# A change to a kernel

A Trainium2 kernel in raw Bass. Each change is traced through the code before it is run; then its result is given, and at the end why.

## The inputs

From the reference program:

~~~python
D_MODEL = 1024
BATCH = 1
SEQ = 256
DEPTH = 1
PLE_DIM = 256
GDN_HEADS = 4
GDN_DK = 128
GDN_DV = 128
CONV_WIDTH = 4
MLSTM_HEADS = 4
MLSTM_DQK = 64
MLSTM_DV = 128
CHUNK = 64
D_FF = -(-(8 * D_MODEL) // (3 * 256)) * 256
GDN_QK = GDN_HEADS * GDN_DK
GDN_V = GDN_HEADS * GDN_DV
ML_QK = MLSTM_HEADS * MLSTM_DQK
ML_V = MLSTM_HEADS * MLSTM_DV
IN_SIZES = (GDN_QK, GDN_QK, GDN_V, GDN_V, GDN_HEADS, GDN_HEADS,
            ML_QK, ML_QK, ML_V, ML_V, MLSTM_HEADS, MLSTM_HEADS,
            D_MODEL, D_MODEL)
IN_WIDTH = 2 * GDN_QK + 2 * GDN_V + 2 * GDN_HEADS + 2 * ML_QK + 2 * ML_V + 2 * MLSTM_HEADS + 2 * D_MODEL
CONV_CH = 2 * GDN_QK + GDN_V
NORM_EPS = 1e-6
DEPTH_2 = 2
N_MIXERS = 2
D_RNN = 128 * round(4 * D_MODEL / (3 * 128))
LRU_BLOCKS = 16
LRU_BLOCK = D_RNN // LRU_BLOCKS
LRU_C = 8.0
FOX_HEADS = 16
FOX_HEAD_DIM = D_MODEL // FOX_HEADS
QUERY_BLOCK = 128
PEER_HEADS = 8
PEER_KEYS = 128
PEER_EXPERTS = PEER_KEYS * PEER_KEYS
PEER_TOPK = 16
def setup_inputs(seed=0):
    out = dict(first_inputs(seed))
    for name, value in second_inputs(seed + 1).items():
        if name != "x":
            out[name + "_2"] = value
    return out
def setup_inputs(seed=0):
    import zlib
    import numpy as np
    out = dict(_drawn_inputs(seed))
    spreads = {}
    factors = {'gdn_norm': 2.963,
     'ml_i_bias': 64.0,
     'ml_norm': 3.13,
     'g_ple': 5.319,
     'l0_mix_norm_g_2': 3.135,
     'l0_lru_conv_b_2': 2.8,
     'l0_lru_ra_b_2': 8.0,
     'l0_lru_ri_b_2': 8.0,
     'l0_ffn_norm_g_2': 3.676,
     'l0_ffn_mod_b_2': 4.596,
     'l1_mix_norm_g_2': 8.0,
     'l1_mix_mod_b_2': 7.51,
     'l1_fox_q_norm_g_2': 8.0,
     'l1_fox_k_norm_g_2': 8.0,
     'l1_ffn_norm_g_2': 4.329,
     'l1_ffn_mod_b_2': 5.663}
    for name, (base, spread) in spreads.items():
        noise = np.random.default_rng([zlib.crc32(name.encode()), seed]).standard_normal(out[name].shape)
        drawn = base * np.exp(spread * noise) if base else spread * noise
        out[name] = __import__('jax').numpy.asarray(drawn.astype(out[name].dtype))
    for name, factor in factors.items():
        out[name] = (out[name] * factor).astype(out[name].dtype)
    return out
~~~

## The kernel

This version passes the check below. Parts that the changes do not touch are left out, as marked.

~~~python
from contextlib import ExitStack
import numpy as np
import concourse.bass as bass
from concourse import mybir
F32 = mybir.dt.float32
F32R = mybir.dt.float32r
U32 = mybir.dt.uint32
ACT = mybir.ActivationFunctionType
ALU = mybir.AluOpType
AX = mybir.AxisListType
P = 128
T = 256
TT = T // P
D = 1024
KD = D // P
EPS = 1e-6
BIG = 1e30
LOWEST = -3e38
RAW = 4
# ... lines 20 to 25 stand in the diff
FF = 2816
FFG = FF // P
BLK = 88
NBLK = 16
FH = 16
FE = 64
PH = 8
TOPK = 16
KEYS = 128
LEVELS = 7
MODS = 4
STREAM = [
# ... lines 38 to 43 left out
    ("peer0_q", 16, 1024, P, True), ("peer0_keys", 2, 1024, P, False), ("peer0_experts", 2 * KEYS, 1024, P, True),
    ("fox_qk", 16, 1024, P, True), ("fox_v", 8, 1024, P, True), ("fox_og", 8, 1024, P, True),
    ("fox_out", 8, 1024, P, True),
    ("peer1_q", 16, 1024, P, True), ("peer1_keys", 2, 1024, P, False), ("peer1_experts", 2 * KEYS, 1024, P, True),
]
DOWN = (8, 8, 6)
TILE0 = {}
CUT0 = {}
# ... lines 52 to 54 left out
    TILE0[_name] = _n
    _n += _count
    if _cut:
        CUT0[_name] = _q
# ... lines 59 to 63 left out
    elif _name in ("mod", "ple", "peer0_keys", "peer1_keys"):
# ... lines 65 to 91 left out
class Steps:
    def __init__(self, eng, sem, own):
        self.eng, self.sem, self.own, self.count, self.last = eng, sem, own, {}, None
    def did(self, ins, name=None):
        if isinstance(name, tuple):
            self.last = name
        else:
            name = name or self.own
            self.count[name] = self.count.get(name, 0) + 1
            self.last = (name, self.count[name])
        ins.then_inc(self.sem(self.last[0]), 1)
    def settle(self):
        self.eng.wait_ge(self.sem(self.last[0]), self.last[1])
# ... lines 105 to 114 left out
def count_outs():
# ... lines 116 to 141 left out
    for layer in range(2):
        stage(f"norm{5 + 2 * layer}", 1)
        stage(f"peer{layer}_q", 16)
        stage(f"peer{layer}_scores", 8)
        stage(f"peer{layer}_turn", TT)
        stage(f"peer{layer}_place", T // 4)
        if layer == 0:
# ... lines 149 to 154 left out
            for kind, h in fox_order():
                if kind != "values":
# ... lines 157 to 159 left out
OUT0 = count_outs()
def lru_out_of(kind, j):
    base = OUT0["lru"]
    if kind in ("x", "g"):
        return base + (2 * j if j == 0 else 2 + 4 * (j - 1)) + (kind == "g")
    return base + (4 * j + 4 if j < NBLK - 1 else 4 * NBLK - 2) + (kind == "ri")
USED0, _n = {}, 0
for _name, _count in (("mv", 2), ("mod", 24 * MODS), ("ffn_down", 2 * KD), ("lru_out", KD), ("peer0_experts", KEYS),
                      ("fox_v", 4), ("peer1_experts", KEYS)):
# ... lines 169 to 179 stand in the diff
        return ("hidden_ready", KEYS * int(name[4]) + s + 1) if kind == "u" else ("tiles_used", USED0[name] + s + 1)
    if name == "mod":
        return "tiles_used", USED0[name] + i + 1
    if name in ("mv", "fox_v"):
        return ("tiles_used", USED0[name] + i // 2 + 1) if i % 2 == 0 else ("outs", OUT0[name] + i + 1)
    if name == "ffn_down":
        m, part_ = i // 3, i % 3
        return ("tiles_used", USED0[name] + 2 * m + part_ + 1) if part_ < 2 else ("outs", OUT0[name] + m + 1)
    if name == "lru_out":
        return ("tiles_used", USED0[name] + i // 2 + 1) if i % 2 == 0 else ("outs", OUT0[name] + i // 2 + 1)
    if name == "lru_in":
        return "outs", lru_out_of("xg"[i % 2], i // 2) + 1
    if name.endswith("keys"):
        return "outs", OUT0[name.replace("keys", "scores")] + 6 + 2 * i
    per_tile = {"branch_a": 2, "branch_b": 2, "ple": 4}.get(name, 1)
    return "outs", OUT0[name] + per_tile * (i + 1)
# ... lines 196 to 200 left out
TILES = [(name, i) for name, count, _, _, _ in STREAM for i in range(count)]
CUTS = [(name, i) for name, count, _, _, cut in STREAM if cut for i in range(count)]
def raw_free(n):
    name, i = TILES[n]
    return ("low_done", CUT0[name] + i + 1) if name in CUT0 else tile_used(name, i)
def cut_free(q):
    return tile_used(*CUTS[q])
def build(nc, streams, xT, pT, consts, vecs, small_w, fox_f_w, lru_gate_w, out):
    with ExitStack() as ctx:
        sem = Signals(nc, ctx)
        def sb(name, shape, dt=F32):
            return ctx.enter_context(nc.sbuf_tensor(name, shape, dt))
        ring = sb("ring", [P, RAW, SLOT])
        high = sb("high", [P, CUT, SLOT], F32R)
        low = sb("low", [P, CUT, SLOT], F32R)
        x = sb("x", [P, KD, T])
        hs = sb("hs", [P, 2, KD, T], F32R)
        wts = sb("wts", [P, 3, 2, T], F32R)
# ... lines 219 to 228 left out
        routeT = sb("routeT", [P, 3, T])
        tiny = sb("tiny", [P, 512])
        with nc.sbuf_tensor("work", [P, KEYS * T], F32) as work:
            pass
        parts_ = ctx.enter_context(nc.sbuf_tensor("parts", [P, 2 * FFG * T], F32R))
        mm = ctx.enter_context(nc.psum_tensor("mm", [P, BANKS, 512], F32))
        ms = ctx.enter_context(nc.psum_tensor("ms", [P, 4, 512], F32))
        def cst(name):
            a_, b_ = CONST0[name]
# ... lines 238 to 243 left out
        ident, upper, ones, heads64, iota = cst("ident"), cst("upper"), cst("ones"), cst("heads"), cst("iota")
        free = [0]
        def area(n, at=None):
            a = free[0] if at is None else at
            free[0] = a + n
            assert free[0] <= KEYS * T
            return work[:, a:a + n]
# ... lines 251 to 276 left out
        X = area(8 * P).rearrange("p (j t) -> p j t", j=8)
# ... lines 278 to 314 left out
        fo = area(KD * T).rearrange("p (j t) -> p j t", j=KD)
        fsq = area(2 * KD * T)
        fd = area(TT * FH * P).rearrange("p (j c t) -> p j c t", j=FH, c=TT)
        fL = area(3 * 384).rearrange("p (j t) -> p j t", j=3)
        fP = area(3 * 384).rearrange("p (j t) -> p j t", j=3)
        fPT = area(3 * 384).rearrange("p (j t) -> p j t", j=3)
# ... lines 321 to 327 stand in the diff
        cand2 = area(PH * 256).rearrange("p (j n) -> p j n", j=PH)
        hot = area(PH * 256)
        hot2 = area(PH * 256)
        top = area(2 * PH * 16).rearrange("p (s j k) -> p j s k", j=PH, s=2)
        topi_flat = area(2 * PH * 16).bitcast(U32)
        topi = topi_flat.rearrange("p (s j k) -> p j s k", j=PH, s=2)
        topf_flat = area(2 * PH * 16)
        topf = topf_flat.rearrange("p (s j k) -> p j s k", j=PH, s=2)
        best = area(PH * 16).rearrange("p (j k) -> p j k", j=PH)
# ... lines 337 to 344 stand in the diff
        placed = work[:, :].rearrange("p (e t) -> p e t", e=KEYS)
        mix = scratch[:, 0:3 * T].rearrange("p (j t) -> p j t", j=3)
        hf = scratch[:, :].rearrange("p (j t) -> p j t", j=KD)
        onehot = scratch[:, :].rearrange("p (b s i n) -> p b s i n", b=2, s=2, i=4)
        def col(a, n):
            return tiny[:, a:a + n]
# ... lines 351 to 383 left out
        def tile_ready(eng, n):
            eng.wait_ge(sem(f"slot{n % RAW}_loaded"), 16 * (n // RAW + 1))
        def out_ready(eng, n):
            eng.wait_ge(sem("outs"), n + 1)
        def out_taken(eng, n):
            eng.wait_ge(sem(f"bank{n % BANKS}_taken"), n // BANKS + 1)
        def taken(n):
            return f"bank{n % BANKS}_taken", n // BANKS + 1
        block = ctx.enter_context(nc.Block())
        @block.sync
        def _(sp_):
# ... lines 395 to 400 left out
            for name, count, width, parts__, cut in STREAM:
                base, src = TILE0[name], streams[name]
                def load(n, which):
                    w = which.shape[-1]
                    sp_.dma_start(ring[0:parts__, n % RAW, 0:w], which).then_inc(sem(f"slot{n % RAW}_loaded"), 16)
                def load_one(i):
                    if base + i >= RAW:
                        what, value = raw_free(base + i - RAW)
                        sp_.wait_ge(sem(what), value)
                    if name == "ffn_down":
                        m, a_ = i // 3, i % 3 * SLOT
# ... lines 412 to 420 left out
                what, value = raw_free(base)
                with sp_.Fori(1, count // RAW) as r:
                    for j in range(RAW):
                        sp_.wait_ge(sem(what), r * RAW + (value + j - RAW))
# ... lines 425 to 429 left out
        def _(pe):
# ... lines 431 to 436 left out
            def slot(n):
                tile_ready(pe, n)
                return ring[:, n % RAW, :]
            def parts_of(name, i, width=SLOT):
                q = CUT0[name] + i
                pe.wait_ge(sem("high_done"), q + 1)
                return q, high[:, q % CUT, 0:width], low[:, q % CUT, 0:width]
            def low_ready(q):
                pe.wait_ge(sem("low_done"), q + 1)
# ... lines 446 to 457 left out
            def group(dst, pairs, first=True):
                for i, (a, b) in enumerate(pairs):
                    ins = pe.matmul(dst, a, b, start=first and i == 0, stop=i == len(pairs) - 1,
                                    skip_group_check=True)
# ... lines 462 to 482 left out
            def dense_tokens(stage, pairs):
                for p_ in range(pairs):
                    for half in range(2):
# ... lines 486 to 495 left out
                        if half == 0:
                            ins_.then_inc(sem("tiles_used"), 1)
# ... lines 498 to 503 left out
            def mods(count):
                for _ in range(2 * count):
# ... lines 506 to 513 left out
                    group(mm[:, MOD_BANK, i:i + 1], [(w[:, k * P:(k + 1) * P], csilu[:, k:k + 1]) for k in range(KD)]) \
                        .then_inc(sem("tiles_used"), 1)
# ... lines 516 to 619 left out
            for i in range(4):
                dst = ms[:, i // 2, (i % 2) * T:(i % 2) * T + P]
                pe.matmul(dst, vn[0][:, i, :], attnT[:, 2 * i, :], start=True, stop=True, skip_group_check=True)
                dst = ms[:, i // 2, (i % 2) * T + P:(i % 2) * T + 2 * P]
# ... lines 624 to 639 left out
            for i in range(4):
                a, o = i // 2, 64 * (i % 2)
                pe.matmul(ms[:, i, 0:P], mq[o:o + 64, a, 0:P], mk[o:o + 64, a, 0:P], start=True, stop=True,
                          skip_group_check=True)
                ins = pe.matmul(ms[:, i, P:3 * P], mq[o:o + 64, a, P:2 * P], mk[o:o + 64, a, :], start=True, stop=True,
                                skip_group_check=True)
# ... lines 646 to 658 left out
            for i in range(4):
                dst = ms[:, i // 2, (i % 2) * T:(i % 2 + 1) * T]
                pe.matmul(dst, mv[:, 0, i * P:(i + 1) * P], ST[:, i, 0:2 * P], start=i % 2 == 0, stop=False,
                          skip_group_check=True)
# ... lines 663 to 687 left out
            for m in range(KD):
                dst = bank(OUT0["ffn_down"] + m)[:, 0:T]
                k0 = 0
                for i, rows in enumerate(DOWN):
# ... lines 692 to 694 left out
                    S.did(ins, "outs") if i == len(DOWN) - 1 else ins.then_inc(sem("tiles_used"), 1)
# ... lines 696 to 714 left out
            for j in range(NBLK):
                for b, kind in enumerate(("x", "g")):
                    q, wh, wl = parts_of("lru_in", 2 * j + b)
                    ws = [(wh[:, k * BLK:(k + 1) * BLK], wl[:, k * BLK:(k + 1) * BLK]) for k in range(KD)]
                    S.did(three_passes(bank(lru_out_of(kind, j))[0:BLK, 0:T], q, ws, hgroups), "outs")
# ... lines 720 to 723 left out
            for m in range(KD):
                dst = bank(OUT0["lru_out"] + m)[:, 0:T]
                for half in range(2):
# ... lines 727 to 729 left out
                    ins = three_passes(dst, q, ws, acts, first=half == 0, last=half == 1)
                    S.did(ins, "outs") if half == 1 else ins.then_inc(sem("tiles_used"), 1)
            def experts(L):
                norm(5 + 2 * L, True)
                h_ready(5 + 2 * L)
                dense(f"peer{L}_q", 16)
                w = [slot(TILE0[f"peer{L}_keys"] + i) for i in range(2)]
                out_taken(pe, OUT0[f"peer{L}_q"] + 15)
                for c in range(TT):
                    for g in range(4):
                        n = OUT0[f"peer{L}_scores"] + 4 * c + g
                        dst = bank(n)
                        for j in range(4 * g, 4 * g + 4):
                            ins = pe.matmul(dst[:, (j % 4) * P:(j % 4 + 1) * P], eq[:, j, c * P:(c + 1) * P],
# ... lines 744 to 749 stand in the diff
                    for s in range(3):
                        ins = pe.transpose(dst[:, s * P:(s + 1) * P], route[:, c, s, :], ident)
                    S.did(ins, "outs")
# ... lines 753 to 759 stand in the diff
                    ins.then_inc(sem("outs"), 1)
                with pe.Fori(0, T // 16) as r:
                    for j in range(4):
# ... lines 763 to 805 stand in the diff
            n = OUT0["fox_small"]
            pe.wait_ge(sem("wfox_loaded"), 16)
            S.did(token_gates(bank(n), wfox), "outs")
            n += 1
            pe.wait_ge(sem("fox_logf"), 1)
            dst = bank(n)
            group(dst[:, 0:16], [(upper, ffs[:, 0, :])])
            ins = group(dst[:, 16:32], [(upper, ffs[:, 1, :]), (ones, ffs[:, 0, :])])
            S.did(ins, "outs")
# ... lines 815 to 817 left out
            for j in range(8):
                n = OUT0["fox_squares"] + j
                pe.wait_ge(sem("fox_sq"), j // 4 + 1)
                S.did(pe.matmul(bank(n), heads64, fsq[:, j * 512:(j + 1) * 512], start=True, stop=True), "outs")
            pe.wait_ge(sem("fox_diag"), 1)
            pe.wait_ge(sem("fox_normal"), 2)
            for kind, hd in fox_order():
                a, o = hd // 2, 64 * (hd % 2)
                if kind == "scores":
                    dst = bank(OUT0[f"fox_scores{hd}"])
                    group(dst[:, 0:P], [(fq3[o:o + 64, a, 0:P], fk3[o:o + 64, a, 0:P]), (ones, fd[:, hd, 0, :])])
                    ins = group(dst[:, P:3 * P], [(fq3[o:o + 64, a, P:2 * P], fk3[o:o + 64, a, :]),
                                                  (ones, fd[:, hd, :, :].rearrange("p c t -> p (c t)"))])
                    S.did(ins, "outs")
                elif kind == "turn":
                    dst = bank(OUT0[f"fox_turn{hd}"])
# ... lines 834 to 837 left out
                else:
# ... lines 839 to 841 left out
                    dst = ms[o:o + 64, a % 4, 0:T]
                    pe.matmul(dst, fv[:, 0, hd * FE:(hd + 1) * FE], fPT[:, hd % 3, 0:2 * P], start=True, stop=False,
                              skip_group_check=True)
# ... lines 845 to 850 left out
        def _(act):
# ... lines 852 to 874 left out
            def ahead(stage, t, more=CUT - 1):
                end = min(CUT0[stage] + t + more, RUN_END[stage])
                while cuts_made[0] <= end:
# ... lines 878 to 881 left out
                    if q >= CUT:
                        what, value = cut_free(q - CUT)
                        act.wait_ge(sem(what), value)
                    rows, width = tile_shape(name, i)
                    act.activation(high[0:rows, q % CUT, 0:width], ring[0:rows, n_ % RAW, 0:width], ACT.Copy) \
                        .then_inc(sem("high_done"), 1)
                    cuts_made[0] += 1
            def evacuate(n, dst, func=ACT.Copy, m=P, width=T):
                out_ready(act, n)
                src = mm[0:m, n % BANKS, 0:width]
                if len(dst.shape) == 3:
                    src = src.rearrange("p (j n) -> p j n", n=P)
# ... lines 894 to 992 left out
            def lru_act(j):
                n = lru_out_of("ra", j)
                out_ready(act, n)
                S.did(act.activation(lr[0:BLK, j, :], mm[0:BLK, n % BANKS, 0:T], ACT.Sigmoid,
                                     bias=v("ra_b", j, j + 1, BLK)), taken(n))
                n = lru_out_of("ri", j)
                out_ready(act, n)
                S.did(act.activation(li[0:BLK, j, :], mm[0:BLK, n % BANKS, 0:T], ACT.Sigmoid,
                                     bias=v("ri_b", j, j + 1, BLK)), taken(n))
                out_taken(act, lru_out_of("ra", j))
                S.did(act.activation(lt[0:BLK, j, :], lr[0:BLK, j, :], ACT.Tanh,
                                     scale=lruc[0:BLK, 5, j:j + 1]), "lru_tanh")
# ... lines 1005 to 1015 left out
            out_taken(act, lru_out_of("g", NBLK - 1))
            S.did(act.activation(lg[0:BLK], lg[0:BLK], ACT.Gelu), "lru_gelu")
            def experts(L):
                ahead(f"peer{L}_q", 0)
                squares(5 + 2 * L)
                root(5 + 2 * L)
                high_parts(5 + 2 * L)
                for j in range(16):
                    ahead(f"peer{L}_q", j)
                    evacuate(OUT0[f"peer{L}_q"] + j, eq[:, j, :])
                for c in range(TT):
# ... lines 1027 to 1074 stand in the diff
            squares(6)
            root(6)
            high_parts(6)
            act.wait_ge(sem("fox_nz"), 1)
            S.did(act.activation(ffe, ffn_, ACT.Exp))
            S.settle()
            S.did(act.activation(ffl, ffe, ACT.Ln, bias=1.0), "fox_ln")
# ... lines 1082 to 1094 left out
            for i in range(FH + 2):
                if i < FH:
# ... lines 1097 to 1100 left out
                    act.activation(fP[:, b, 0:P], fL[:, b, 0:P], ACT.Exp, bias=fnm[:, b, 0:1],
                                   accum_out=fsum[:, b, 0:1])
                    S.did(act.activation(fP[:, b, P:3 * P], fL[:, b, P:3 * P], ACT.Exp, bias=fnm[:, b, 1:2],
# ... lines 1104 to 1110 left out
        @block.gpsimd
        def _(pool):
            def cut_low(rows, width, raw_slot, cut_slot):
                pool.tensor_tensor(low[0:rows, cut_slot, 0:width], ring[0:rows, raw_slot, 0:width],
                                   high[0:rows, cut_slot, 0:width].bitcast(F32), ALU.subtract) \
                    .then_inc(sem("low_done"), 1)
            def cut_one(name, i):
# ... lines 1118 to 1123 stand in the diff
                if not name.endswith("experts"):
                    for i in range(count):
# ... lines 1126 to 1137 stand in the diff
        def _(dve):
            S = Steps(dve, sem, "dve_step")
            def tt(out_, a, b, op, name=None):
                S.did(dve.tensor_tensor(out_, a, b, op), name)
            def ts(out_, a, s1, s2, op0, op1=None, name=None):
                S.did(dve.tensor_scalar(out_, a, s1, s2, op0, *([op1] if op1 is not None else [])), name)
            def stt(out_, a, s, b, op0, op1, name=None, **kw):
                S.did(dve.scalar_tensor_tensor(out=out_, in0=a, scalar=s, in1=b, op0=op0, op1=op1, **kw), name)
            def bank(n, m=P, width=T):
                out_ready(dve, n)
                return mm[0:m, n % BANKS, 0:width]
            def norm(i, gain):
                n = OUT0[f"norm{i}"]
                src = bank(n)
                if i >= 1:
                    S.settle()
                ts(rstd[:, :], src, 1.0 / D, EPS, ALU.mult, ALU.add, taken(n))
# ... lines 1155 to 1159 left out
                for k in range(KD):
                    dst, name = (x, "x_done" if k == KD - 1 else None) if i == 3 else (hf, "h_scaled")
                    stt(dst[:, k, :], x[:, k, :], gain[:, k:k + 1], rstd[:, :], ALU.mult, ALU.mult, name)
# ... lines 1163 to 1182 left out
            src = bank(n, width=32).rearrange("p (c j) -> p c j", c=TT)
# ... lines 1184 to 1345 left out
            dve.wait_ge(sem("tiles_used"), USED0["mod"] + 24 * MODS)
# ... lines 1347 to 1361 left out
            def residual(stage, gate=None):
                for j in range(KD):
                    n = OUT0[stage] + j
                    src = bank(n)
# ... lines 1366 to 1373 left out
            for j in range(FFG):
                out_taken(dve, OUT0["ffn_up"] + 2 * j)
                n = OUT0["ffn_up"] + 2 * j + 1
                src = bank(n)
# ... lines 1378 to 1381 left out
            for j in range(KD):
                n = OUT0["ple"] + j
                out_taken(dve, OUT0["ple_gate"] + j)
                src = bank(n)
# ... lines 1386 to 1427 left out
            out_taken(dve, lru_out_of("ri", NBLK - 1))
            S.settle()
            ts(lr[0:BLK], lt[0:BLK], 1.0, None, ALU.add)
# ... lines 1431 to 1435 left out
            ts(lc[0:BLK], lr[0:BLK], 2.0, -1.0, ALU.mult, ALU.add)
# ... lines 1437 to 1440 left out
            for j in range(NBLK):
                S.did(dve.tensor_tensor_scan(lr[0:BLK, j, :], lc[0:BLK, j, :], li[0:BLK, j, :], 0.0, ALU.mult, ALU.add))
# ... lines 1443 to 1445 left out
                tt(lt[0:BLK, j, :], lr[0:BLK, j, :], lg[0:BLK, j, :], ALU.mult)
                cut_parts(ys[0:BLK, 0, j, :], ys[0:BLK, 1, j, :], lt[0:BLK, j, :], "lru_y")
            residual("lru_out", mod[:, 16:24])
            def experts(L):
                i = 1 + 2 * L
                norm(5 + 2 * L, modg[:, 8 * i:8 * i + 8])
# ... lines 1452 to 1493 stand in the diff
                    stt(x[:, m, :], ms[:, m // 2, (m % 2) * T:(m % 2 + 1) * T], g, x[:, m, :], ALU.mult, ALU.add,
                        "x_done" if m == KD - 1 else None)
            def route_tile(L, c):
                for g in range(4):
                    out_taken(dve, OUT0[f"peer{L}_scores"] + 4 * c + g)
                if c or L:
                    S.settle()
                def best16(vals, idx, src, spare, count):
                    for rnd in range(2):
                        s = src if rnd == 0 else spare
                        lo, hi = 8 * rnd, 8 * rnd + 8
                        for j in range(count):
                            S.did(dve.max(vals(j)[:, lo:hi], s(j)))
                        S.settle()
                        for j in range(count):
                            S.did(dve.max_index(idx(j)[:, lo:hi], vals(j)[:, lo:hi], s(j)))
                        if rnd == 0:
                            for j in range(count):
                                S.did(dve.match_replace(spare(j), vals(j)[:, 0:8], src(j), LOWEST))
# ... lines 1513 to 1518 left out
                for j in range(PH):
                    tt(cand4[:, j], top[:, j, 0, :].unsqueeze(2).to_broadcast([P, 16, 16]),
                       top[:, j, 1, :].unsqueeze(1).to_broadcast([P, 16, 16]), ALU.add)
                S.settle()
                besti3 = besti.rearrange("p (j k) -> p j k", j=PH)
                best16(lambda j: best[:, j, :], lambda j: besti3[:, j, :],
# ... lines 1525 to 1533 stand in the diff
                for s in range(2):
                    hot3 = hot.rearrange("p (q a) -> p q a", a=16)
                    tt(hot3, partf[:, s, :].unsqueeze(2).to_broadcast([P, P, 16]),
                       iota[:, 0:16].unsqueeze(1).to_broadcast([P, P, 16]), ALU.is_equal)
                    S.settle()
                    hot4 = hot.rearrange("p (j k a) -> p j k a", j=PH, k=16)
                    prod = hot2.rearrange("p (j k a) -> p j k a", j=PH, k=16)
                    for j in range(PH):
                        tt(prod[:, j], hot4[:, j], topf[:, j, s, :].unsqueeze(1).to_broadcast([P, 16, 16]), ALU.mult)
# ... lines 1543 to 1554 stand in the diff
            n = OUT0["fox_small"]
            src = bank(n, width=32).rearrange("p (c j) -> p c j", c=TT)
            tt(ffz, src, v("fox_fb").unsqueeze(1).to_broadcast([P, TT, 16]), ALU.add, taken(n))
            S.settle()
            ts(ffs, ffz, -1.0, None, ALU.mult)
            S.settle()
            tt(ffn_, ffs, ffz, ALU.min, "fox_nz")
# ... lines 1562 to 1564 left out
            tt(ffs, ffs, ffl, ALU.add)
# ... lines 1566 to 1568 left out
            S.did(dve.tensor_copy(fcum, bank(n, width=32).rearrange("p (c j) -> p c j", c=TT)), taken(n))
# ... lines 1570 to 1577 left out
            for s, f in enumerate((fq, fk)):
# ... lines 1579 to 1594 left out
            for i in range(FH + 4):
                if i < FH:
                    b = i % 3
                    n = OUT0[f"fox_scores{i}"]
                    src = bank(n, width=384)
# ... lines 1600 to 1645 left out
def kernel(**inputs):
# ... lines 1647 to 1678 left out
    for L in range(2):
        s[f"peer{L}_q"] = columns(a[f"l{L}_peer_q_w_2"])
        keys = np.stack([a[f"l{L}_peer_subkey1_2"], a[f"l{L}_peer_subkey2_2"]], 1)
# ... lines 1682 to 1738 left out
~~~

## The check

Each version is built for the chip and then run in the instruction-level simulator with its race detector on. The run must end, and the outputs must be finite and agree with the reference within bounds. A version can fail by a data race, a semaphore race, a deadlock, NaN or inf, wrong values, a read of memory that it has not written, or a refusal by the build. The simulator fills memory that was never written with NaN and refuses most reads of bytes that still belong to an earlier tile.

## Change 1, to the kernel above

~~~diff
--- before.py
+++ after.py
@@ -20,6 +20,7 @@
 CUT = 3
 SLOT = 1024
 UNROLL = 6
+EARLY = 36
 LAG = 2
 BANKS = 4
 GH = 4
@@ -169,11 +170,16 @@
     USED0[_name] = _n
     _n += _count
 def expert_tile(i):
+    if i < EARLY:
+        return "u", i
+    if i < 2 * EARLY:
+        return "v", i - EARLY
+    i -= 2 * EARLY
     if i < LAG:
-        return "u", i
-    if i >= 2 * KEYS - LAG:
-        return "v", i - KEYS
-    return ("u", LAG + (i - LAG) // 2) if (i - LAG) % 2 == 0 else ("v", (i - LAG) // 2)
+        return "u", EARLY + i
+    if i >= 2 * (KEYS - EARLY) - LAG:
+        return "v", EARLY + i - (KEYS - EARLY)
+    return ("u", EARLY + LAG + (i - LAG) // 2) if (i - LAG) % 2 == 0 else ("v", EARLY + (i - LAG) // 2)
 def tile_used(name, i):
     if name.endswith("experts"):
         kind, s = expert_tile(i)
@@ -321,7 +327,7 @@
         fy = area(2 * T).rearrange("p (j t) -> p j t", j=2)
         fq3 = fq.rearrange("p (j t) -> p j t", j=KD)
         fk3 = fk.rearrange("p (j t) -> p j t", j=KD)
-        eq = area(16 * T, 0).rearrange("p (j t) -> p j t", j=16)
+        eq = area(16 * T, EARLY * T).rearrange("p (j t) -> p j t", j=16)
         es = area(TT * 16 * KEYS).rearrange("p (c j n) -> p c j n", c=TT, j=16)
         es2 = area(16 * KEYS).rearrange("p (j n) -> p j n", j=16)
         cand = area(PH * 256).rearrange("p (j n) -> p j n", j=PH)
@@ -337,8 +343,8 @@
         besti = area(PH * 16).bitcast(U32)
         part = area(2 * PH * 16).bitcast(U32).rearrange("p (s k) -> p s k", s=2)
         partf = area(2 * PH * 16).rearrange("p (s k) -> p s k", s=2)
-        shifted = area(PH * 16).rearrange("p (j k) -> p j k", j=PH)
-        expo = area(PH * 16).rearrange("p (j k) -> p j k", j=PH)
+        shifted = area(TT * PH * 16).rearrange("p (c j k) -> p c j k", c=TT, j=PH)
+        expo = area(TT * PH * 16).rearrange("p (c j k) -> p c j k", c=TT, j=PH)
         sums = area(PH)
         rsums = area(PH)
         route = area(TT * 3 * P).rearrange("p (c s k) -> p c s k", c=TT, s=3)
@@ -744,6 +750,37 @@
                                             w[j // 8][:, (j % 8) * P:(j % 8 + 1) * P], start=True, stop=True,
                                             skip_group_check=True)
                         S.did(ins, "outs")
+                q0 = CUT0[f"peer{L}_experts"]
+                body = 2 * UNROLL
+                def products(dsts, i, r, acts_of, first):
+                    q = (q0 + i) % CUT
+                    pe.wait_ge(sem("high_done"), r * body + (q0 + i + 1))
+                    for s_, (a_, b_) in enumerate(((0, 0), (0, 1), (1, 0))):
+                        if s_ == 2:
+                            pe.wait_ge(sem("low_done"), r * body + (q0 + i + 1))
+                        w_ = (high, low)[a_][:, q, :]
+                        for k in range(KD):
+                            ins_ = pe.matmul(dsts[k], w_[:, k * P:(k + 1) * P], acts_of(b_, k),
+                                             start=first(k) and s_ == 0, stop=False, skip_group_check=True)
+                    return ins_
+                def hidden(s_, i, r, steps, first=False):
+                    if not first:
+                        pe.wait_ge(sem("hidden_taken"), r * steps + (KEYS * L + s_ - 3 + 1))
+                    products([mm[:, s_ % 3, 0:T]] * KD, i, r, lambda b_, k: hs[:, b_, k, :],
+                             lambda k: k == 0).then_inc(sem("hidden_ready"), 1)
+                def values(s_, i, r, steps, first=False):
+                    pe.wait_ge(sem("weighted"), r * steps + (KEYS * L + s_ + 1))
+                    products([ms[:, m // 2, (m % 2) * T:(m % 2 + 1) * T] for m in range(KD)], i, r,
+                             lambda b_, k: wts[:, s_ % 3, b_, :],
+                             lambda k: first and k % 2 == 0).then_inc(sem("tiles_used"), 1)
+                for j in range(4):
+                    out_taken(pe, OUT0[f"peer{L}_scores"] + 4 + j)
+                for j in range(body):
+                    hidden(j, j, 0, 0, first=j < 3)
+                with pe.Fori(1, EARLY // body) as r:
+                    for j in range(body):
+                        hidden(j, j, r, body)
+                pe.wait_ge(sem("hidden_taken"), KEYS * L + EARLY)
                 for c in range(TT):
                     dst = bank(OUT0[f"peer{L}_turn"] + c)
                     pe.wait_ge(sem("routed"), TT * L + c + 1)
@@ -753,7 +790,8 @@
                 n0 = OUT0[f"peer{L}_place"]
                 def place(n, wait_taken, wait_hot, b):
                     pe.wait_ge(sem(taken(n)[0]), wait_taken)
-                    pe.wait_ge(sem("onehots"), wait_hot)
+                    pe.wait_ge(sem("first_onehots"), wait_hot)
+                    pe.wait_ge(sem("second_onehots"), wait_hot)
                     for i in range(4):
                         ins = pe.matmul(mm[:, n % BANKS, i * P:(i + 1) * P], onehot[:, b, 0, i, :],
                                         onehot[:, b, 1, i, :], start=True, stop=True, skip_group_check=True)
@@ -763,43 +801,25 @@
                         place(n0 + j, r + (n0 + j) // BANKS, r * 4 + (T // 4 * L + j + 1), j % 2)
                 for j in range(4):
                     out_taken(pe, n0 + T // 4 - 4 + j)
-                q0 = CUT0[f"peer{L}_experts"]
-                def products(dsts, i, r, ws_of, acts_of, first):
-                    q = (q0 + i) % CUT
-                    pe.wait_ge(sem("high_done"), r * (2 * UNROLL) + (q0 + i + 1))
-                    for s_, (a_, b_) in enumerate(((0, 0), (0, 1), (1, 0))):
-                        if s_ == 2:
-                            pe.wait_ge(sem("low_done"), r * (2 * UNROLL) + (q0 + i + 1))
-                        w = (high, low)[a_][:, q, :]
-                        for k in range(KD):
-                            ins_ = pe.matmul(dsts[k], w[:, k * P:(k + 1) * P], acts_of(b_, k),
-                                             start=first(k) and s_ == 0, stop=False, skip_group_check=True)
-                    return ins_
-                def hidden(j, i, r, wait_free):
-                    if wait_free is not None:
-                        pe.wait_ge(sem("hidden_taken"), wait_free)
-                    products([mm[:, j % 3, 0:T]] * KD, i, r, None, lambda b_, k: hs[:, b_, k, :],
-                             lambda k: k == 0).then_inc(sem("hidden_ready"), 1)
-                def values(j, i, r, first):
-                    pe.wait_ge(sem("weighted"), r * UNROLL + (KEYS * L + j + 1))
-                    products([ms[:, m // 2, (m % 2) * T:(m % 2 + 1) * T] for m in range(KD)], i, r, None,
-                             lambda b_, k: wts[:, j % 3, b_, :],
-                             lambda k: first and k % 2 == 0).then_inc(sem("tiles_used"), 1)
+                for j in range(body):
+                    values(j, EARLY + j, 0, 0, first=j == 0)
+                with pe.Fori(1, EARLY // body) as r:
+                    for j in range(body):
+                        values(j, EARLY + j, r, body)
                 def step(j, r, first=False):
-                    i = j if first and j < LAG else 2 * j - LAG
-                    hidden(j, i, r, None if first and j < 3 else r * UNROLL + (KEYS * L + j - 3 + 1))
+                    hidden(EARLY + j, 2 * EARLY + (j if first and j < LAG else 2 * j - LAG), r, UNROLL)
                     if not (first and j < LAG):
-                        values(j - LAG, i + 1, r, first and j == LAG)
+                        values(EARLY + j - LAG, 2 * EARLY + 2 * j - LAG + 1, r, UNROLL)
                 for j in range(UNROLL):
                     step(j, 0, True)
-                with pe.Fori(1, KEYS // UNROLL) as r:
+                last = (KEYS - EARLY) // UNROLL
+                with pe.Fori(1, last) as r:
                     for j in range(UNROLL):
                         step(j, r)
-                last = KEYS // UNROLL
-                for j in range(KEYS - last * UNROLL):
+                for j in range(KEYS - EARLY - last * UNROLL):
                     step(j, last)
                 for s_ in range(KEYS - LAG, KEYS):
-                    values(s_, KEYS + s_, 0, False)
+                    values(s_, KEYS + s_, 0, 0)
             experts(0)
             norm(6, True)
             h_ready(6)
@@ -1027,48 +1047,86 @@
                     for g in range(4):
                         evacuate(OUT0[f"peer{L}_scores"] + 4 * c + g, es[:, c, 4 * g:4 * g + 4, :], width=512)
                 ahead(f"peer{L}_experts", 0)
-                for c in range(TT):
-                    act.wait_ge(sem("best_shifted"), TT * L + c + 1)
-                    S.did(act.activation(expo, shifted, ACT.Exp), "best_exp")
+                q0, t0 = CUT0[f"peer{L}_experts"], TILE0[f"peer{L}_experts"]
+                body = 2 * UNROLL
+                def cut_high(i, r, used=None):
+                    act.wait_ge(sem(f"slot{(t0 + i) % RAW}_loaded"), r * (16 * body // RAW) + 16 * ((t0 + i) // RAW + 1))
+                    if used is not None:
+                        act.wait_ge(sem(used[0]), used[1])
+                    act.activation(high[:, (q0 + i) % CUT, :], ring[:, (t0 + i) % RAW, :], ACT.Copy) \
+                        .then_inc(sem("high_done"), 1)
+                def early(j, r):
+                    act.wait_ge(sem("hidden_ready"), r * body + (KEYS * L + j + 1))
+                    dst = placed[:, bass.ds(r * body + j, 1), :]
+                    act.activation(dst.rearrange("p e t -> p (e t)"), mm[:, j % 3, 0:T], ACT.Gelu) \
+                        .then_inc(sem("hidden_taken"), 1)
+                    cut_high(j + CUT, r)
+                for part_ in range(TT):
+                    with act.Fori(*((0, EARLY // body - 1) if part_ == 0 else (EARLY // body - 1, EARLY // body))) as r:
+                        for j in range(body):
+                            early(j, r)
+                    act.wait_ge(sem("best_shifted"), TT * L + part_ + 1)
+                    S.did(act.activation(expo[:, part_], shifted[:, part_], ACT.Exp), "best_exp")
                 for c in range(TT):
                     n = OUT0[f"peer{L}_turn"] + c
                     evacuate(n, routeT[:, :, c * P:(c + 1) * P], width=384)
                 n0 = OUT0[f"peer{L}_place"]
-                with act.Fori(0, T // 16) as r:
+                def second_onehots(r, j):
+                    d = onehot[:, j % 2, 1, :, :]
+                    act.wait_ge(sem("key_distances"), r * 4 + (T // 4 * L + j + 1))
+                    act.activation(d, d, ACT.Square).then_inc(sem("distances_squared"), 1)
+                    act.wait_ge(sem("distances_squared"), r * 4 + (T // 4 * L + j + 1))
+                    act.activation(d, d, ACT.Relu, bias=1.0, scale=-1.0).then_inc(sem("second_onehots"), 1)
+                def place(r, j):
+                    act.wait_ge(sem("outs"), r * 4 + (n0 + j + 1))
+                    dst = placed[:, EARLY:KEYS, bass.ds(r * 16 + 4 * j, 4)].rearrange("p e t -> p t e")
+                    src = mm[:, (n0 + j) % BANKS, :].rearrange("p (t e) -> p t e", t=4)
+                    act.activation(dst, src[:, :, EARLY:KEYS], ACT.Copy).then_inc(sem("place_copied"), 1)
+                for j in range(4):
+                    second_onehots(0, j)
+                    if j >= 2:
+                        place(0, j - 2)
+                with act.Fori(1, T // 16) as r:
                     for j in range(4):
-                        act.wait_ge(sem("outs"), r * 4 + (n0 + j + 1))
-                        dst = placed[:, :, bass.ds(r * 16 + 4 * j, 4)].rearrange("p e t -> p t e")
-                        act.activation(dst, mm[:, (n0 + j) % BANKS, :].rearrange("p (t e) -> p t e", t=4), ACT.Copy) \
-                            .then_inc(sem(taken(n0 + j)[0]), 1)
-                q0, t0 = CUT0[f"peer{L}_experts"], TILE0[f"peer{L}_experts"]
-                def cut_high(i, r):
-                    act.wait_ge(sem(f"slot{(t0 + i) % RAW}_loaded"),
-                                r * (16 * 2 * UNROLL // RAW) + 16 * ((t0 + i) // RAW + 1))
-                    ahead_ = 0 if isinstance(r, int) else UNROLL
-                    what, value = cut_free(q0 + i + 2 * ahead_ - CUT)
-                    act.wait_ge(sem(what), r * UNROLL + (value - ahead_))
-                    act.activation(high[:, (q0 + i) % CUT, :], ring[:, (t0 + i) % RAW, :], ACT.Copy) \
-                        .then_inc(sem("high_done"), 1)
-                def gelu(j, r, first=False):
-                    act.wait_ge(sem("hidden_ready"), r * UNROLL + (KEYS * L + j + 1))
-                    if not (first and j < 3):
-                        act.wait_ge(sem("weighted"), r * UNROLL + (KEYS * L + j - 3 + 1))
+                        second_onehots(r, j)
+                        place(r, j - 2)
+                for j in (2, 3):
+                    place(T // 16 - 1, j)
+                with act.Fori(0, EARLY // body) as r:
+                    for j in range(body):
+                        cut_high(EARLY + j + CUT, r, ("tiles_used", r * body + (USED0[f"peer{L}_experts"] + j + 1)))
+                def gelu(j, r):
+                    act.wait_ge(sem("hidden_ready"), r * UNROLL + (KEYS * L + EARLY + j + 1))
+                    act.wait_ge(sem("weighted"), r * UNROLL + (KEYS * L + EARLY + j - 3 + 1))
                     act.activation(mix[:, j % 3, :], mm[:, j % 3, 0:T], ACT.Gelu).then_inc(sem("hidden_taken"), 1)
+                def two_highs(j, r):
+                    for i in (2 * j + 1, 2 * j + 2):
+                        if i < CUT or (isinstance(r, int) and r * body + i >= 2 * (KEYS - EARLY)):
+                            continue
+                        what, value = cut_free(q0 + 2 * EARLY + i + body - CUT)
+                        if isinstance(r, int) and r == 0:
+                            what, value = cut_free(q0 + 2 * EARLY + i - CUT)
+                        elif isinstance(r, int):
+                            what, value = cut_free(q0 + 2 * EARLY + r * body + i - CUT)
+                        else:
+                            value = r * UNROLL + (value - UNROLL)
+                        cut_high(2 * EARLY + i, r, (what, value))
                 for j in range(UNROLL):
-                    gelu(j, 0, True)
-                    for i in ((3,) if j == 0 else (4,) if j == 1 else (2 * j + 1, 2 * j + 2)):
-                        cut_high(i, 0)
-                with act.Fori(1, KEYS // UNROLL) as r:
+                    gelu(j, 0)
+                    if j == 0:
+                        cut_high(2 * EARLY + 3, 0)
+                    elif j == 1:
+                        cut_high(2 * EARLY + 4, 0)
+                    else:
+                        two_highs(j, 0)
+                last = (KEYS - EARLY) // UNROLL
+                with act.Fori(1, last) as r:
                     for j in range(UNROLL):
                         gelu(j, r)
-                        cut_high(2 * j + 1, r)
-                        cut_high(2 * j + 2, r)
-                last = KEYS // UNROLL
-                for j in range(KEYS - last * UNROLL):
+                        two_highs(j, r)
+                for j in range(KEYS - EARLY - last * UNROLL):
                     gelu(j, last)
-                    for i in (2 * j + 1, 2 * j + 2):
-                        if 2 * UNROLL * last + i < 2 * KEYS:
-                            cut_high(2 * UNROLL * last + i, 0)
+                    two_highs(j, last)
                 cuts_made[0] = q0 + 2 * KEYS
             experts(0)
             ahead("fox_qk", 0)
@@ -1118,6 +1176,17 @@
                 q, n = CUT0[name] + i, TILE0[name] + i
                 pool.wait_ge(sem("high_done"), q + 1)
                 cut_low(*tile_shape(name, i), n % RAW, q % CUT)
+            def second_onehots(L):
+                for c in range(TT):
+                    out_taken(pool, OUT0[f"peer{L}_turn"] + c)
+                n0 = OUT0[f"peer{L}_place"]
+                with pool.Fori(0, T // 16) as r:
+                    for j in range(4):
+                        pool.wait_ge(sem("outs"), r * 4 + (n0 + j - 2 + 1))
+                        keys = routeT[:, 1, bass.ds(r * 16 + 4 * j, 4)]
+                        pool.tensor_tensor(onehot[:, j % 2, 1, :, :], iota.unsqueeze(1).to_broadcast([P, 4, P]),
+                                           keys.unsqueeze(2).to_broadcast([P, 4, P]), ALU.subtract) \
+                            .then_inc(sem("key_distances"), 1)
             for name, count, _, _, is_cut in STREAM:
                 if not is_cut:
                     continue
@@ -1126,12 +1195,18 @@
                         cut_one(name, i)
                     continue
                 q0, t0, body = CUT0[name], TILE0[name], 2 * UNROLL
-                for i in range(body):
+                def loop(first, last):
+                    with pool.Fori(first, last) as r:
+                        for i in range(body):
+                            pool.wait_ge(sem("high_done"), r * body + (q0 + i + 1))
+                            cut_low(P, SLOT, (t0 + i) % RAW, (q0 + i) % CUT)
+                loop(0, EARLY // body)
+                for i in range(EARLY, EARLY + CUT):
                     cut_one(name, i)
-                with pool.Fori(1, count // body) as r:
-                    for i in range(body):
-                        pool.wait_ge(sem("high_done"), r * body + (q0 + i + 1))
-                        cut_low(P, SLOT, (t0 + i) % RAW, (q0 + i) % CUT)
+                second_onehots(int(name[4]))
+                for i in range(EARLY + CUT, EARLY + body):
+                    cut_one(name, i)
+                loop(EARLY // body + 1, count // body)
                 for i in range(count // body * body, count):
                     cut_one(name, i)
         @block.vector
@@ -1452,42 +1527,58 @@
                 for c in range(TT):
                     route_tile(L, c)
                 for c in range(TT):
+                    slot_weights(L, c)
+                for c in range(TT):
                     out_taken(dve, OUT0[f"peer{L}_turn"] + c)
-                def onehots(r, j, b, used):
-                    if used is not None:
-                        dve.wait_ge(sem("outs"), used)
+                n0 = OUT0[f"peer{L}_place"]
+                def onehots(r, j):
+                    dve.wait_ge(sem("outs"), r * 4 + (n0 + j - 2 + 1))
                     for k in range(4):
                         t = r * 16 + (4 * j + k)
-                        dve.tensor_scalar(onehot[:, b, 0, k, :], iota, routeT[:, 0, bass.ds(t, 1)],
-                                          routeT[:, 2, bass.ds(t, 1)], ALU.is_equal, ALU.mult)
-                        ins = dve.tensor_scalar(onehot[:, b, 1, k, :], iota, routeT[:, 1, bass.ds(t, 1)], None,
-                                                ALU.is_equal)
-                    ins.then_inc(sem("onehots"), 1)
-                n0 = OUT0[f"peer{L}_place"]
-                with dve.Fori(0, T // 16) as r:
+                        ins = dve.tensor_scalar(onehot[:, j % 2, 0, k, :], iota, routeT[:, 0, bass.ds(t, 1)],
+                                                routeT[:, 2, bass.ds(t, 1)], ALU.is_equal, ALU.mult)
+                    ins.then_inc(sem("first_onehots"), 1)
+                def weigh_early(r, j):
+                    dve.wait_ge(sem("place_copied"), r * 4 + (T // 4 * L + j + 1))
+                    units = placed[:, 0:EARLY, bass.ds(r * 16 + 4 * j, 4)].rearrange("p e t -> p t e")
+                    weights = mm[:, (n0 + j) % BANKS, :].rearrange("p (t e) -> p t e", t=4)[:, :, 0:EARLY]
+                    dve.tensor_tensor(units, weights, units, ALU.mult).then_inc(sem(taken(n0 + j)[0]), 1)
+                dve.wait_ge(sem("hidden_taken"), KEYS * L + EARLY)
+                for j in range(4):
+                    onehots(0, j)
+                    if j >= 2:
+                        weigh_early(0, j - 2)
+                with dve.Fori(1, T // 16) as r:
                     for j in range(4):
-                        onehots(r, j, j % 2, r * 4 + (n0 + j - 2 + 1))
-                def weigh(j, r, first=False):
-                    s_ = KEYS * L + j + 1
-                    dve.wait_ge(sem("hidden_taken"), r * UNROLL + s_)
-                    g = placed[:, bass.ds(r * UNROLL + j, 1), :].rearrange("p e t -> p (e t)")
-                    dve.tensor_tensor(mix[:, j % 3, :], mix[:, j % 3, :], g, ALU.mult).then_inc(sem("hidden_weighted"), 1)
-                    if not (first and j < 3):
-                        dve.wait_ge(sem("tiles_used"), r * UNROLL + (USED0[f"peer{L}_experts"] + j - 3 + 1))
-                    dve.wait_ge(sem("hidden_weighted"), r * UNROLL + s_)
-                    dve.tensor_copy(wts[:, j % 3, 0, :], mix[:, j % 3, :]).then_inc(sem("weighted_high"), 1)
-                    dve.wait_ge(sem("weighted_high"), r * UNROLL + s_)
-                    dve.tensor_tensor(wts[:, j % 3, 1, :], mix[:, j % 3, :], wts[:, j % 3, 0, :].bitcast(F32),
+                        onehots(r, j)
+                        weigh_early(r, j - 2)
+                for j in (2, 3):
+                    weigh_early(T // 16 - 1, j)
+                def cut_weighted(j, src, r, s_):
+                    dve.wait_ge(sem("tiles_used"), r * UNROLL + (USED0[f"peer{L}_experts"] + s_ - 3 + 1))
+                    dve.tensor_copy(wts[:, j % 3, 0, :], src).then_inc(sem("weighted_high"), 1)
+                    dve.wait_ge(sem("weighted_high"), r * UNROLL + (KEYS * L + s_ + 1))
+                    dve.tensor_tensor(wts[:, j % 3, 1, :], src, wts[:, j % 3, 0, :].bitcast(F32),
                                       ALU.subtract).then_inc(sem("weighted"), 1)
-                for j in range(4):
+                def units(s_, r):
+                    return placed[:, bass.ds(r * UNROLL + s_, 1), :].rearrange("p e t -> p (e t)")
+                def weigh(j, r):
+                    dve.wait_ge(sem("hidden_taken"), r * UNROLL + (KEYS * L + EARLY + j + 1))
+                    dve.tensor_tensor(mix[:, j % 3, :], mix[:, j % 3, :], units(EARLY + j, r), ALU.mult) \
+                        .then_inc(sem("hidden_weighted"), 1)
+                    dve.wait_ge(sem("hidden_weighted"), r * UNROLL + ((KEYS - EARLY) * L + j + 1))
+                    cut_weighted(j, mix[:, j % 3, :], r, EARLY + j)
+                for j in range(BANKS):
                     out_taken(dve, n0 + T // 4 - 4 + j)
-                for j in range(UNROLL):
-                    weigh(j, 0, True)
-                with dve.Fori(1, KEYS // UNROLL) as r:
+                with dve.Fori(0, EARLY // UNROLL) as r:
+                    for j in range(UNROLL):
+                        cut_weighted(j, units(j, r), r, j)
+                last = (KEYS - EARLY) // UNROLL
+                with dve.Fori(0, last) as r:
                     for j in range(UNROLL):
                         weigh(j, r)
-                for j in range(KEYS - KEYS // UNROLL * UNROLL):
-                    weigh(j, KEYS // UNROLL)
+                for j in range(KEYS - EARLY - last * UNROLL):
+                    weigh(j, last)
                 dve.wait_ge(sem("tiles_used"), USED0[f"peer{L}_experts"] + KEYS)
                 for m in range(KD):
                     g = mod[:, 24 * i + 16 + m:24 * i + 17 + m]
@@ -1525,9 +1616,7 @@
                        lambda j: cand[:, j, :], lambda j: cand2[:, j, :], PH)
                 ts(part[:, 0, :], besti, 4, None, ALU.logical_shift_right)
                 ts(part[:, 1, :], besti, 15, None, ALU.bitwise_and)
-                if c or L:
-                    dve.wait_ge(sem("best_exp"), TT * L + c)
-                tt(shifted, best, best[:, :, 0:1].to_broadcast([P, PH, 16]), ALU.subtract, "best_shifted")
+                tt(shifted[:, c], best, best[:, :, 0:1].to_broadcast([P, PH, 16]), ALU.subtract, "best_shifted")
                 S.settle()
                 S.did(dve.tensor_copy(partf, part))
                 S.settle()
@@ -1543,12 +1632,14 @@
                     S.settle()
                     S.did(dve.tensor_reduce(route[:, c, s, :], hot2.rearrange("p (q a) -> p q a", a=16), AX.X,
                                             ALU.add))
+            def slot_weights(L, c):
                 dve.wait_ge(sem("best_exp"), TT * L + c + 1)
-                S.did(dve.tensor_reduce(sums, expo, AX.X, ALU.add))
+                S.settle()
+                S.did(dve.tensor_reduce(sums, expo[:, c], AX.X, ALU.add))
                 S.settle()
                 S.did(dve.reciprocal(rsums, sums))
                 S.settle()
-                tt(route[:, c, 2, :].rearrange("p (j k) -> p j k", j=PH), expo,
+                tt(route[:, c, 2, :].rearrange("p (j k) -> p j k", j=PH), expo[:, c],
                    rsums.unsqueeze(2).to_broadcast([P, PH, 16]), ALU.mult, "routed")
             experts(0)
             norm(6, modg[:, 16:24])
~~~

### Trace

1. Hunks in order.
- `EARLY = 36`; `expert_tile` gives 36 u tiles, 36 v tiles, then interleaves the other 92 pairs with LAG 2.
- `eq` moves to offset `EARLY * T` of `work`. `shifted` and `expo` double.
- PE: 36 `hidden` steps before the turns; `place` waits on `first_onehots` and `second_onehots`; 36 `values`; then 92 steps.
- ACT: `early`, part of the one-hots, `place_copied`, `cut_high` with an optional wait, and a new `two_highs`.
- Pool: `key_distances`, and split loops for `low`.
- DVE: `slot_weights`, `weigh_early`, `cut_weighted`, `weigh` over 92 units.
- `route_tile`: `shifted[:, c]`; the weights move out.

2. Tile order. i=35 is u35, i=36 is v0, i=71 is v35. Local i-72: 0,1 are u36,u37; 2 is u38; 3 is v36; 180 is u127; 181 is v125; 182,183 are v126,v127. PE step j=2 takes 72+2 and 72+3, which match. The tail `step(0, 15)` takes local 178, which is u126. The last `values` use 254 and 255. These agree. The host packing lines are left out.

3. Space. From 9216: `eq` ends at 13312, `es` 17408, `es2` 19456, `cand` 21504, `cand2` 23552, `hot` 25600, `hot2` 27648, `top` to `topf` 28416, `best` and `besti` 28672, `part` and `partf` 29184, `shifted` and `expo` 29696, sums 29712, `route` 30480. That is below 32768. `placed[:, 0:36]` is 0..9215, so early Gelu writes miss every routing buffer.

4. Early hidden. Do banks 0 to 2 still hold scores? `out_taken(pe, OUT0[...scores] + 4 + j)` covers all four banks. Hidden s waits for `hidden_taken` of s-3. ACT trips are Fori(0,2) and Fori(2,3), 12 each. `cut_high(j + CUT, r)` follows `hidden_ready` of j, which frees the same high and low slot; cuts 0..38 exist afterwards. Pool cuts low 0..35, then 36..38. `best_shifted` comes from DVE, which waits only for scores there. This closes.

5. Placement. Pool writes `onehot[:, j % 2, 1]` after `outs` of j-2 and after both turns were taken, so earlier readers of `scratch` are behind it. ACT squares, waits on `distances_squared`, and applies relu(1-d²), which is 1 at d=0 and 0 elsewhere. PE waits for both halves. ACT copies rows 36.. from the bank, then DVE reads the same bank after `place_copied` and alone raises the taken count, so no two engines meet in a bank. `weigh_early` has one PSUM input; Pool touches only SBUF. The operands are legal.

6. Early values. `cut_weighted` waits for `tiles_used` of s-3, and DVE runs 6×6=36 of them. ACT cuts 39..74 after `tiles_used` of j, which frees slot (q0+36+j)%3. PE starts `ms` only at value 0. `hidden_weighted` grows 92 per layer, matching `(KEYS - EARLY) * L`. This closes, with local tiles 0,1,2 cut.

7. Interleaved cuts, r=0. ACT cuts 3 at j=0, 4 at j=1, then `two_highs` gives 5,6; 7,8; 9,10; 11,12. Local 0..12 are cut, so `high_done` stands at q0+72+13 (written "+13" below).

8. Trip r=1, j=0. `two_highs(0, r)` runs `for i in (2 * j + 1, 2 * j + 2)`, i=1 and 2. The guard is `if i < CUT or (isinstance(r, int) and ...)`: `continue`. Does the first clause depend on r? It does not; 1<3 and 2<3, so both are skipped although they stand for local tiles 13 and 14. The removed loop called `cut_high(2 * j + 1, r)` and `cut_high(2 * j + 2, r)` for every j. Nothing else cuts 13 or 14.

9. What follows at r=1. PE step 0 uses local 10 and 11 (+11, +12); step 1's hidden uses local 12 (+13), then `values` of local 13 waits for +14. ACT passes `gelu(1, r)` and calls `two_highs(1, r)` with i=3, local 15. Its free wait is for local 12, which is done. The load of tile 15 needs low of local 11, also done. It waits for tile 15's ring slot and writes high slot (q0+72+15)%3, giving +14.

10. Pool wakes on +14 for its own index, local 13: `cut_low(P, SLOT, (t0 + i) % RAW, (q0 + i) % CUT)` reads tile 13's ring slot. Is the DMA of tile 13 ordered before that read? Pool has no wait on any `slot…_loaded`; it depended on ACT having waited for that tile's own slot. ACT waited for tile 15's slot, another of the four semaphores. The Trainium skill's DMA page says completion is not FIFO per issuing engine and only the full semaphore count shows the data landed. SP's own waits are on `low_done`, not on tile 13's load. Between the ring write of tile 13 and Pool's read there is therefore no wait on tile 13's own load. In addition, PE multiplies high slot data of local 10 as though it were tile 13: stale but finite, and wrong.

11. Does it run on? Every wait at r=1 can be met with the count two behind. ACT ends the trip having cut through local 24, count +23. At r=2 j=0, local 25 and 26 are skipped as well. PE step 0: hidden local 22 (+23) passes, `values` local 23 needs +24. ACT passes `gelu(0, r)` and then waits in `gelu(1, r)` for the hidden of local 24, which stands behind that `values` on PE. Nobody raises `high_done`: a certain deadlock, one trip later.

12. Remaining places. `slot_weights` waits for `best_exp` and settles before reuse of `sums`, so it closes. Pool's loops cover 0..35, 36..47, 48..251 and 252..255.

13. Ranking. The root is `i < CUT` testing the index inside a trip. The first consequence is Pool reading ring tile 13 with no wait on its load, at r=1 of layer 0. Wrong products follow at once, and the hang at r=2 is certain if the run gets that far. The forecast is a data race, with a deadlock as the alternative should the detector accept the queue's issue order.

Verdict before the run: it fails with a data race (chance of passing: 3 in 100).

### Result

The version deadlocked.

~~~text
DeadlockException: Deadlock detected!
simulate(): machine quiescent with 41 timeline(s) still parked — deadlock:
  core 0 I-15611: parked on SemWait { wait: SyncWait { sync_type: semaphore, id: 175, ant_name: Some("hidden_ready"), wait_mode: sem_ge_reg, wait_value: None, wait_reg: Some("Activation_tmp_15607") }, receive_overhead_ns: 4 }
  core 0 I-17306: parked on SemWait { wait: SyncWait { sync_type: semaphore, id: 118, ant_name: Some("high_done"), wait_mode: sem_ge_reg, wait_value: None, wait_reg: Some("Pool_tmp_17303") }, receive_overhead_ns: 35 }
  core 0 I-21050: parked on SemWait { wait: SyncWait { sync_type: semaphore, id: 110, ant_name: Some("low_done"), wait_mode: sem_ge_reg, wait_value: None, wait_reg: Some("SP_tmp_554") }, receive_overhead_ns: 0 }
  core 0 I-21156: parked on SemWait { wait: SyncWait { sync_type: semaphore, id: 176, ant_name: Some("hidden_taken"), wait_mode: sem_ge_reg, wait_value: None, wait_reg: Some("DVE_tmp_19543") }, receive_overhead_ns: 11 }
  core 0 I-9325: parked on SemWait { wait: SyncWait { sync_type: semaphore, id: 118, ant_name: Some("high_done"), wait_mode: sem_ge_reg, wait_value: None, wait_reg: Some("PE_tmp_9322") }, receive_overhead_ns: 29 }
[cut]
~~~

## Trying a fix

Step 11 found this deadlock: ACT is parked on `hidden_ready`, PE and Pool on `high_done`, DVE on `hidden_taken`, SP on `low_done`; the rest is cut. A repair must cut both tiles in every later trip. Calls with `r` equal to 0 start at `i` 5, so `i < CUT` can go.

~~~diff
--- before.py
+++ after.py
@@ -1102,5 +1102,5 @@
                 def two_highs(j, r):
                     for i in (2 * j + 1, 2 * j + 2):
-                        if i < CUT or (isinstance(r, int) and r * body + i >= 2 * (KEYS - EARLY)):
+                        if isinstance(r, int) and r * body + i >= 2 * (KEYS - EARLY):
                             continue
                         what, value = cut_free(q0 + 2 * EARLY + i + body - CUT)
~~~

Trips 1 to 14 now cut twelve tiles each, local 13 to 180, and the tail cuts 181 to 183, so `high_done` matches every consumer and each cut again waits for its own load. The free waits of `i` 1 and 2 name local 10 and 11, both interleaved. No space changes. The residual risk is a hidden fault in the later trips or in layer 1; the counts recounted there agree. Chance of passing: 88 in 100.

The patched version passed the check.

The run confirms that both layers finish once every call of `two_highs` in a rolled trip cuts two tiles; the patched version was not run on a chip. The patch cures the fault: the end-of-stream guard stays, and ACT again waits for each tile's own slot before Pool reads it. It adds no wait beyond those of `cut_high` for the restored cuts, gives up nothing of the change, and the printed code shows no other place to mend.

## Why change 1 failed

The rule comes from the code: ACT must raise `high_done` once per tile in stream order, and PE and Pool count those increments. Before the change, the first trip named its own tiles and the rolled loop called `cut_high` for both indices with no test. A chip would hang too: the Trainium skill's page on debugging hangs names unsatisfiable semaphore waits as a cause.

The trace in hindsight. Step 13 went wrong. Steps 8, 9 and 11 hold; then step 13 ranked the race first: "The forecast is a data race, with a deadlock as the alternative". It took the missing wait seen in trip 1 as the likelier report, because it comes one trip earlier.

Step 10 does show that Pool's read of ring tile 13 has no wait on that tile's own load. But the same semaphore counts put that load several tiles earlier: SP may issue it once `low_done` covers local 9. The read is late, and the run reported no race. Whether the detector orders the two through SP's queue is not shown. The DMA page's warning about completion order concerns the chip, which was not run.

Step 11 had called the deadlock certain, and a certain fault goes above a possible one. The patched version does not have the second fault: each tile is cut by ACT, after a wait on its own `slot…_loaded`, before Pool is released for it.

To carry over. When a skip meant for a loop's first tiles moves into a helper shared with rolled trips, test it with the absolute tile index and count increments against waits for two trips. If that count proves a deadlock, rank it above an earlier race when it is not known whether the detector orders the two accesses by another path. The missing wait is still worth mending.
